# A change to a kernel

A Trainium2 kernel in raw Bass. Each change is traced through the code before it is run; then its result is given, and at the end why.

## The inputs

From the reference program:

~~~python
D_MODEL = 1024
BATCH = 1
SEQ = 1024
DEPTH = 1
CHUNK = 64
RET_HEADS = 8
RET_DQK = 64
RET_DV = 128
SB_HEADS = 8
SB_DH = 64
SB_BLOCK = 128
D_FF = 4 * D_MODEL
ROPE_BASE = 10000.0
EPS = 1e-6
RET_QK = RET_HEADS * RET_DQK
RET_V = RET_HEADS * RET_DV
SB_W = SB_HEADS * SB_DH
IN_SPLITS = (RET_QK, RET_QK, RET_V, RET_V, SB_W, SB_W, SB_W, D_MODEL, D_MODEL)
D_IN = 2 * RET_QK + 2 * RET_V + 3 * SB_W + 2 * D_MODEL
kernel_name = "hybrid_retention_stickbreaking_block"
_drawn_inputs = setup_inputs
def setup_inputs(seed: int = 0) -> dict:
    key = jax.random.key(seed)
    ks = jax.random.split(key, 18)
    nrm = jax.random.normal
    f32 = jnp.float32
    x = nrm(ks[0], (BATCH, SEQ, D_MODEL), f32)
    c = nrm(ks[1], (BATCH, D_MODEL), f32)
    offset = jax.random.randint(ks[2], (BATCH, 1), 0, 256, dtype=jnp.int32) * CHUNK
    positions = (offset + jnp.arange(SEQ, dtype=jnp.int32)[None, :]).astype(jnp.int32)
    ada_w = nrm(ks[3], (DEPTH, D_MODEL, 6 * D_MODEL), f32) * D_MODEL ** -0.5
    ada_b = 0.01 * nrm(ks[4], (DEPTH, 6 * D_MODEL), f32)
    pre_mix_g = 1.0 + 0.02 * nrm(ks[5], (DEPTH, D_MODEL), f32)
    post_mix_g = 1.0 + 0.02 * nrm(ks[6], (DEPTH, D_MODEL), f32)
    pre_ffn_g = 1.0 + 0.02 * nrm(ks[7], (DEPTH, D_MODEL), f32)
    post_ffn_g = 1.0 + 0.02 * nrm(ks[8], (DEPTH, D_MODEL), f32)
    w_in = nrm(ks[9], (DEPTH, D_MODEL, D_IN), f32) * D_MODEL ** -0.5
    ret_gn_g = 1.0 + 0.02 * nrm(ks[10], (DEPTH, RET_V), f32)
    w_ret_branch = nrm(ks[11], (DEPTH, RET_V, D_MODEL), f32) * RET_V ** -0.5
    w_sb_branch = nrm(ks[12], (DEPTH, SB_W, D_MODEL), f32) * SB_W ** -0.5
    w_out = nrm(ks[13], (DEPTH, D_MODEL, D_MODEL), f32) * D_MODEL ** -0.5
    w_ff1 = nrm(ks[14], (DEPTH, D_MODEL, D_FF), f32) * D_MODEL ** -0.5
    w_ff2 = nrm(ks[15], (DEPTH, D_FF, D_MODEL), f32) * D_FF ** -0.5
    return {"x": x, "c": c, "positions": positions, "ada_w": ada_w, "ada_b": ada_b,
            "pre_mix_g": pre_mix_g, "post_mix_g": post_mix_g, "pre_ffn_g": pre_ffn_g,
            "post_ffn_g": post_ffn_g, "w_in": w_in, "ret_gn_g": ret_gn_g,
            "w_ret_branch": w_ret_branch, "w_sb_branch": w_sb_branch, "w_out": w_out,
            "w_ff1": w_ff1, "w_ff2": w_ff2}
def setup_inputs(seed=0):
    import zlib
    import numpy as np
    out = dict(_drawn_inputs(seed))
    spreads = {}
    factors = {'ada_b': 3.199,
     'pre_mix_g': 3.441,
     'post_mix_g': 4.805,
     'pre_ffn_g': 53.121,
     'post_ffn_g': 81.11,
     'ret_gn_g': 60.729}
    for name, (base, spread) in spreads.items():
        noise = np.random.default_rng([zlib.crc32(name.encode()), seed]).standard_normal(out[name].shape)
        drawn = base * np.exp(spread * noise) if base else spread * noise
        out[name] = __import__('jax').numpy.asarray(drawn.astype(out[name].dtype))
    for name, factor in factors.items():
        out[name] = (out[name] * factor).astype(out[name].dtype)
    return out
~~~

## The kernel

This version passes the check below. Parts that the changes do not touch are left out, as marked.

~~~python
import math
from contextlib import ExitStack
import numpy as np
import concourse.bass as bass
from concourse import mybir
P = 128
D = 1024
S = 1024
T = S // P
KC = D // P
HALF = 512
CHUNK = 64
RET_HEADS, RET_DK, RET_DV = 8, 64, 128
SB_HEADS, SB_DH = 8, 64
D_FF = 4 * D
EPS = 1e-6
IN_SPLITS = (512, 512, 1024, 1024, 512, 512, 512, D, D)
PIECE = 2048
RAW = PIECE // 2
STICK_G, STICK_TILES = 2, 16
GATE_G, GATE_TILES = 2, 16
RET_G, RET_TILES = 4, 20
MERGE_G, MERGE_TILES = 4, 8
OUT_G, OUT_TILES = 8, 4
FF_G, FF_TILES = 8, 24
PC_STICK = 0
PC_GATE = PC_STICK + 3 * STICK_G
PC_RET = PC_GATE + 3 * GATE_G
PC_MERGE = PC_RET + 3 * RET_G
PC_OUT = PC_MERGE + 2 * MERGE_G
PC_FF = PC_OUT + OUT_G
PIECES = PC_FF + 4 * FF_G
TL_STICK = 1
TL_GATE = TL_STICK + STICK_G * STICK_TILES
TL_RET = TL_GATE + GATE_G * GATE_TILES
TL_MERGE = TL_RET + RET_G * RET_TILES
TL_OUT = TL_MERGE + MERGE_G * MERGE_TILES
TL_FF = TL_OUT + OUT_G * OUT_TILES
EA_STICK = 16
EA_GATE = EA_STICK + 16 * STICK_G
EA_RET = EA_GATE + 8 * GATE_G
EA_MERGE = EA_RET + 8 * RET_G
EA_OUT = EA_MERGE + 4 * MERGE_G
EA_FF = EA_OUT + OUT_TILES * OUT_G
EV_GATE = 0
EV_RET = EV_GATE + 8 * GATE_G
EV_MERGE = EV_RET + 12 * RET_G
EV_FF = EV_MERGE + 4 * MERGE_G
ADA_V = 8
RAW_STICK = 0
RAW_STICK_IT = 6 + 2 * ADA_V
RAW_GATE = RAW_STICK + STICK_G * RAW_STICK_IT
RAW_RET = RAW_GATE + 6 * GATE_G
RAW_MERGE = RAW_RET + 6 * RET_G
RAW_OUT = RAW_MERGE + 4 * MERGE_G
RAW_FF = RAW_OUT + 2 * OUT_G
C_C, C_PREMIX, C_PREFFN, C_ADAB, C_GN = 0, 8, 16, 24, 72
C_KDEC, C_ROW2, C_ROW, C_CHUNK, C_FREQ, C_END = 80, 88, 96, 104, 108, 140
MIX = [(c, slice(0, S)) for c in range(6)] + [(c, slice(th * HALF, (th + 1) * HALF)) for th in range(2) for c in (6, 7)]
STICK_TILE = ([("q", 0, 0), ("k", 0, 1)] + [("v", t, (2 + t) % 4) for t in range(4)] +
              [("q", 1, 1), ("k", 1, 3)] + [("v", t, 1 + 2 * (t % 2)) for t in range(4, 8)] +
              [("q", 0, 0), ("k", 0, 1), ("q", 1, 1), ("k", 1, 3)])
STICK_BESIDE = ({1: 6, 3: 7, 4: 8, 5: 9, 6: 10, 7: 11}, {3: 14, 7: 15})
ADA_ORDER = (1, 0, 2, 4, 3, 5)
TT = ((0, 0), (1, 0), (0, 1), (1, 1))
class Steps:
    def __init__(self, eng, sem):
        self.eng, self.sem, self.n, self.add = eng, sem, 0, None
    def __call__(self, instruction):
        self.n += 1
        instruction.then_inc(self.sem, 1)
        self.eng.wait_ge(self.sem, self.n if self.add is None else self.add + self.n)
    def enter(self, it, per):
        self.add, self.first, self.per = it * per, self.n, per
    def leave(self, turns):
        assert self.n - self.first == self.per, (self.n - self.first, self.per)
        self.n, self.add = self.first + turns * self.per, None
def build_block(nc, x, wstream, ada, ada_rows, smalls, pos, ident, maskd, dprime, adab, postg, out, m1_dram, mods, x2_dram):
    f32, f32r, bf16, i32 = mybir.dt.float32, mybir.dt.float32r, mybir.dt.bfloat16, mybir.dt.int32
    ALU, ACT = mybir.AluOpType, mybir.ActivationFunctionType
    ds = bass.ds
    ctx = ExitStack()
    with ctx:
        def sem(name):
            return ctx.enter_context(nc.semaphore(name))
        def sb(name, shape, dt, c=ctx):
            return c.enter_context(nc.sbuf_tensor(name, shape, dt))
# ... lines 88 to 95 left out
        ones = sb("ones", [P, 1], f32)
# ... lines 97 to 123 left out
        with ExitStack() as c:
            sbt_hi = sb("sbt_hi", [P, 4, S], f32r, c)
            sbt_lo = sb("sbt_lo", [P, 4, S], f32r, c)
            with ExitStack() as c2:
                qk_hi = sb("qk_hi", [P, 2, S], f32r, c2)
                qk_lo = sb("qk_lo", [P, 2, S], f32r, c2)
                vs = sb("vs", [P, T, 256], f32, c2)
                aT = sb("aT", [P, 2, S], f32, c2)
                sg = sb("sg", [P, 2, S], f32, c2)
                uu = sb("uu", [P, 2, S + 8], f32, c2)
                on = sb("on", [P, P], f32, c2)
                acc = sb("acc", [P, HALF], f32, c2)
                silu_c = sb("silu_c", [P, KC], f32, c2)
                id_b = sb("id_b", [P, P], bf16, c2)
                msk_b = sb("msk_b", [P, P], bf16, c2)
            with ExitStack() as c2:
                m1s = sb("m1s", [P, KC, S], f32, c2)
        with ExitStack() as c:
            r_hi = sb("r_hi", [P, KC, S], f32r, c)
            r_lo = sb("r_lo", [P, KC, S], f32r, c)
            with ExitStack() as c2:
# ... lines 145 to 161 left out
        def halves(ap):
            return ap.rearrange("p (a n) -> p a n", a=2)
        gT = qkT[:, :, :].rearrange("p (h a) n -> p h (a n)", h=2)
        ps = ctx.enter_context(nc.psum_tensor("ps", [P, 8, HALF], f32))
        pg = ps[:, 0:4, :]
        px = ps[:, 4:8, :]
# ... lines 168 to 170 left out
        def norm_bank(u):
            bank = u if u < 7 else 0 if u == 7 else 2 + (u - 8) % 5
            return ps[:, bank, :], 0 if u < 7 else 1 if u == 7 else u - 5 if u < 13 else u - 4
        def at_bank(u):
            first = u % 2 if u < 8 else 0
            return px[:, first:2, :].rearrange("p a n -> p (a n)")
        smalls_in, x_in0, x_in1, c_ready = sem("smalls_in"), sem("x_in0"), sem("x_in1"), sem("c_ready")
        raw_full = [sem("raw_full0"), sem("raw_full1")]
        zero_set = sem("zero_set")
        w_split = sem("w_split")
# ... lines 181 to 183 left out
        ada_acc = sem("ada_acc")
        ada_mm, ada_ev, mods_out = sem("ada_mm"), sem("ada_ev"), sem("mods_out")
# ... lines 186 to 190 left out
        z_done, sg_done, scan_done, a_done = sem("z_done"), sem("sg_done"), sem("scan_done"), sem("a_done")
# ... lines 192 to 210 left out
        def _(sp):
            def load(src, slot, after):
                if after is not None:
                    sp.wait_ge(*after)
                sp.dma_start(raw[:, slot, :], src).then_inc(raw_full[slot], 16)
            sp.dma_start(sm[:, :], smalls[:, :]).then_inc(smalls_in, 16)
            sp.dma_start(pos_i[:, :], pos[:, :]).then_inc(smalls_in, 16)
            sp.dma_start(id_f[:, :], ident[:, :]).then_inc(smalls_in, 16)
            sp.dma_start(msk_f[:, :], maskd[:, :]).then_inc(smalls_in, 16)
            xv = x.rearrange("(t p) d -> p t d", p=P)
            sp.dma_start(xs[:, 0:4, :], xv[:, 0:4, :]).then_inc(x_in0, 16)
            load(wstream[0, :, :], 0, None)
            load(wstream[1, :, :], 1, None)
            sp.dma_start(xs[:, 4:8, :], xv[:, 4:8, :]).then_inc(x_in1, 16)
            for n in range(ADA_V):
                sp.dma_start(ada_s[:, 2 * n:2 * n + 2, :],
                             ada[2 * n:2 * n + 2, :, :].rearrange("k p n -> p k n")).then_inc(ada_in[n], 16)
            load(wstream[2, :, :], 0, (w_split, 2))
            load(wstream[3, :, :], 1, (w_split, 4))
            with sp.Fori(0, STICK_G) as g:
                def weight(j, after):
                    load(wstream[ds(6 * g + j, 1), :, :].rearrange("a p n -> (a p) n"), j % 2, after)
                def ada_half_in(m, after):
                    load(ada_rows[ds(16 * g + m, 1), :, :].rearrange("a p n -> (a p) n"), m % 2, after)
                def row_out(sub, hv):
                    sp.wait_ge(ada_ev, 2 + 4 * g + 2 * sub + hv + 1)
                    sp.dma_start(mods[ds(2 * g + sub, 1), hv * HALF:(hv + 1) * HALF], acc[0:1, :]).then_inc(mods_out, 16)
                for m in range(16):
                    sub, n = divmod(m, 8)
                    if m == 8:
                        for j in (4, 5):
                            weight(j, (ada_acc, 16 * g + 3 + j))
                    if m == 12:
                        for j in (6, 7):
                            weight(j, (ada_acc, 16 * g + 5 + j))
                    after = {0: (w_split, 12 * g + 6), 1: (w_split, 12 * g + 8), 8: (w_split, 12 * g + 10), 9: (w_split, 12 * g + 12),
                             12: (w_split, 12 * g + 14), 13: (w_split, 12 * g + 16)}.get(m, (ada_acc, 16 * g + m - 1))
                    ada_half_in(m, after)
                    if n == 5:
                        row_out(sub, 0)
                    if m == 9:
                        row_out(0, 1)
                for j in (8, 9):
                    weight(j, (ada_acc, 16 * g + 7 + j))
                row_out(1, 1)
            with sp.Fori(PC_GATE + 2, PIECES) as n:
                for slot in range(2):
                    load(wstream[ds(2 * n + slot, 1), :, :].rearrange("a p n -> (a p) n"), slot,
                         (w_split, 4 * n + 2 * slot - 2))
            ov = out.rearrange("(t p) d -> p t d", p=P)
            for t in range(T):
                sp.wait_ge(fin_ready, t + 1)
                sp.dma_start(ov[:, t, :], y[:, t, :]).then_inc(out_done, 16)
            sp.wait_ge(out_done, 16 * T)
        @block.gpsimd
        def _(pool):
            def piece(n, use, slot, free):
                if free is not None:
                    pool.wait_ge(gemm_done, free)
                for h in range(2):
                    part = slice(h * RAW, (h + 1) * RAW)
                    pool.wait_ge(raw_full[h], 16 * use)
                    nc.gpsimd.tensor_tensor(w_hi[:, slot, part], raw[:, h, :], zero[:, 0:1].broadcast_to([P, RAW]), ALU.add).then_inc(w_split, 1)
                    pool.wait_ge(w_split, 4 * n + 2 * h + 1)
                    nc.gpsimd.tensor_tensor(w_lo[:, slot, part], raw[:, h, :], w_hi[:, slot, part].bitcast(f32),
                                            ALU.subtract).then_inc(w_split, 1)
            nc.gpsimd.memset(zero[:, :], 0.0).then_inc(zero_set, 1)
            pool.wait_ge(zero_set, 1)
            piece(0, 1, 0, TL_STICK)
            piece(1, 2, 1, TL_STICK)
            with pool.Fori(0, STICK_G) as g:
                for j, use, slot, free in ((2, 7, 0, 8), (3, 10, 0, 16), (4, 13, 1, 12)):
                    piece(3 * g + j, (RAW_STICK_IT // 2) * g + use, slot, TL_STICK + STICK_TILES * g + free)
            for j, free in ((2, 4), (3, 8), (4, 16), (5, 20)):
                piece(PC_GATE + j, RAW_GATE // 2 + j + 1, j % 2, TL_GATE + free)
            with pool.Fori(0, RET_G // 2) as g:
                for j, slot, free in ((0, 0, 0), (1, 1, 0), (2, 0, 8), (3, 1, 16), (4, 0, 20), (5, 1, 28)):
                    piece(PC_RET + 6 * g + j, RAW_RET // 2 + 6 * g + j + 1, slot,
                          TL_RET + 2 * RET_TILES * g + free)
            with pool.Fori(0, MERGE_G) as g:
                for j, slot, free in ((0, 0, -4), (1, 1, 0)):
# ... lines 292 to 300 left out
        def _(pe):
            def tile(outp, lhs, rhs, chunks, sem=gemm_done):
                for k in range(chunks):
                    (lh, ll), (rh, rl) = lhs(k), rhs(k)
                    nc.tensor.matmul(outp, lh, rh, start=(k == 0), stop=False)
                    nc.tensor.matmul(outp, lh, rl, start=False, stop=False)
                    last = nc.tensor.matmul(outp, ll, rh, start=False, stop=(k == chunks - 1))
                last.then_inc(sem, 1)
            def piece_T(n, slot, xh, xl, free, banks=pg, chunks=KC, cols=256, order=TT, sem=gemm_done):
                pe.wait_ge(w_split, 4 * n + 4)
                for j, (m, th) in enumerate(order):
                    if free(j) is not None:
                        pe.wait_ge(*free(j))
                    tile(banks[:, j % 4, :],
                         lambda k: tuple(w[:, slot, k * cols + m * P:k * cols + (m + 1) * P] for w in (w_hi, w_lo)),
                         lambda k: (xh[:, k, th * HALF:(th + 1) * HALF], xl[:, k, th * HALF:(th + 1) * HALF]),
                         chunks, sem)
            def piece_N(n, slot, xh, xl, free, chunks=KC, cols=256, after=None, tiles=range(T)):
                pe.wait_ge(w_split, 4 * n + 4)
                for t in tiles:
                    if free(t) is not None:
                        pe.wait_ge(*free(t))
                    tile(pg[:, t % 4, 0:cols],
                         lambda k: (xh[:, k, t * P:(t + 1) * P], xl[:, k, t * P:(t + 1) * P]),
                         lambda k: tuple(w[:, slot, k * cols:(k + 1) * cols] for w in (w_hi, w_lo)),
                         chunks)
                    if after:
                        after(t)
            pe.sem_inc(gemm_done, 1)
            pe.wait_ge(smalls_in, 64)
            def x_transposed(u):
                th, c = divmod(u, KC)
                pe.wait_ge(n1_x, 4 * (th + 1))
                bank, left = norm_bank(u)
                if left:
                    pe.wait_ge(ev_act, left)
                for q in range(4):
                    last = nc.tensor.transpose(bank[:, q * P:(q + 1) * P],
                                               xs[:, 4 * th + q, c * P:(c + 1) * P], id_f[:, :])
                last.then_inc(n1_tr, 1)
            for u in range(7):
                x_transposed(u)
            for v in range(2):
                pe.wait_ge(ada_sum, ADA_V * (v + 1))
                for c in range(KC):
                    last = nc.tensor.matmul(px[:, 3, v * KC + c:v * KC + c + 1], sg[:, v, c * P:(c + 1) * P],
                                            ones[:, 0:1], start=True, stop=True)
                last.then_inc(ada_mm, 1)
            for u in range(7, 16):
                x_transposed(u)
            def passes(outp, hi, lo, r_hi_, r_lo_, start, stop):
                nc.tensor.matmul(outp, hi, r_hi_, start=start, stop=False)
                nc.tensor.matmul(outp, hi, r_lo_, start=False, stop=False)
                return nc.tensor.matmul(outp, lo, r_hi_, start=False, stop=stop)
            def stick_pair(g, sub):
                G, base = 2 * g + sub, 32 * g + 16 * sub
                def scores(s):
# ... lines 358 to 363 left out
                    if s >= 2:
                        pe.wait_ge(sg_done, 2 * base + 2 * (s - 1))
                    for o in range(0, w, HALF):
                        n = min(HALF, w - o)
                        bank = pg[:, 2 * h + o // HALF, :]
                        passes(bank[:, 0:n], *(t[rows_, 0, i * P:(i + 1) * P] for t in (qk_hi, qk_lo)),
                               *(t[rows_, 1, o:o + n] for t in (qk_hi, qk_lo)), True, o + n < w)
                    nc.tensor.matmul(bank[:, n - P:n], id_b[:, :], msk_b[:, :], start=False, stop=True).then_inc(z_done, 1)
                def weights_transposed(u):
                    i, first = u // 2, (u % 2 if u < 8 else 0)
                    pe.wait_ge(a_done, base + u + 1)
                    if u >= 8:
                        pe.wait_ge(at_ready, base + u)
                    elif u >= 2:
                        pe.wait_ge(at_ready, base + u - 1)
                    for b in range(i + 1):
                        last = nc.tensor.transpose(px[:, first + b // 4, (b % 4) * P:(b % 4 + 1) * P],
                                                   sg[:, u % 2, b * P:(b + 1) * P], id_f[:, :])
                    last.then_inc(at_tr, 1)
                def times_v(u):
                    i, h = divmod(u, 2)
                    pe.wait_ge(at_ready, base + u + 1)
                    if h == 0 and i:
                        pe.wait_ge(on_ready, 8 * G + i)
                    e = slice((2 * sub + h) * SB_DH, (2 * sub + h + 1) * SB_DH)
                    for b in range(i + 1):
                        last = nc.tensor.matmul(px[:, 2, h * SB_DH:(h + 1) * SB_DH], aT[:, u % 2, b * P:(b + 1) * P],
                                                vs[:, b, e], start=(b == 0), stop=(b == i))
                    if h == 1:
                        last.then_inc(av_done, 1)
                def ada_row(hv):
                    pe.wait_ge(ada_acc, 8 * G + 4 * (hv + 1))
                    nc.tensor.matmul(px[0:1, 3, :], ones[:, 0:1], acc[:, :], start=True, stop=True).then_inc(ada_mm, 1)
                def beside(s, part):
                    if sub == 1 or s < 4:
                        per = 4 if sub == 0 else 2
                        j, first = (6, 14)[sub] + per * s // KC, per * s % KC + per // 2 * part
                        stick_tile(g, j, first, first + per // 2)
                    else:
                        stick_tile(g, 8 + s - 4, 4 * part, 4 * part + 4)
                for s in range(16 + 5):
                    if s < 16:
                        scores(s)
                    if s < 8:
                        beside(s, 0)
                    if 2 <= s < 18:
                        weights_transposed(s - 2)
                    if s < 8:
                        beside(s, 1)
                    if 3 <= s < 19:
                        times_v(s - 3)
                    if s == 5:
                        ada_row(0)
                    if s >= 6 and s % 2 == 0:
                        i = s // 2 - 3
                        pe.wait_ge(on_ready, 8 * G + i + 1)
                        if i == 0:
                            pe.wait_ge(ada_ev, 2 + 2 * G + 1)
                        else:
                            pe.wait_ge(sbt_ready, 16 * G + 2 * i)
                        nc.tensor.transpose(px[:, 3, 0:P], on[:, :], id_f[:, :]).then_inc(on_tr, 1)
                pe.wait_ge(sbt_ready, 16 * G + 16)
                ada_row(1)
            def stick_tile(g, j, k0=0, k1=KC):
                kind, tok, bank = STICK_TILE[j]
                piece = 1 if kind == "v" else 0 if j < 12 else 2
                slot, ea, low = piece % 2, EA_STICK + 16 * g, 8 * g
                if k0 == 0:
                    if j in (0, 2, 12):
                        pe.wait_ge(w_split, 4 * (3 * g + piece) + 4)
                    if j in (0, 2):
                        pe.wait_ge(n1_split, 16 if j == 0 else 32)
                    left = {4: (qk_low, low + 1), 5: (qk_low, low + 2), 6: (ev_act, ea + 6), 7: (ev_act, ea + 4), 8: (qk_low, low + 3),
                            9: (qk_low, low + 4), 10: (ev_act, ea + 9), 11: (ev_act, ea + 10), 14: (qk_low, low + 6)}.get(j)
                    if left:
                        pe.wait_ge(*left)
                for k in range(k0, k1):
                    if kind == "v":
                        l, r_ = ((a[:, k, tok * P:(tok + 1) * P] for a in (a_hi, a_lo)), (w[:, slot, k * 256:(k + 1) * 256] for w in (w_hi, w_lo)))
                    else:
                        m = "qk".index(kind)
                        l, r_ = ((w[:, slot, k * 256 + m * P:k * 256 + (m + 1) * P] for w in (w_hi, w_lo)),
                                 (a[:, k, tok * HALF:(tok + 1) * HALF] for a in (a_hi, a_lo)))
                    last = passes(pg[:, bank, 0:256 if kind == "v" else HALF], *l, *r_, k == 0, k == KC - 1)
                if k1 == KC:
                    last.then_inc(gemm_done, 1)
            with pe.Fori(0, STICK_G) as g:
                for j in range(6):
                    stick_tile(g, j)
                pe.wait_ge(ev_act, EA_STICK + 16 * g + 6)
                stick_pair(g, 0)
                stick_tile(g, 12)
                stick_tile(g, 13)
                pe.wait_ge(qk_low, 8 * g + 6)
                stick_pair(g, 1)
            for g in range(GATE_G):
                ea, ev = EA_GATE + 8 * g, EV_GATE + 8 * g
                n = PC_GATE + 3 * g
                piece_T(n, g % 2, a_hi, a_lo, lambda j: (ev_dve, ev - 3 + j) if g else None)
                piece_T(n + 1, 1 - g % 2, a_hi, a_lo, lambda j: (ev_act, ea + j + 1))
                piece_T(n + 2, g % 2, sbt_hi, sbt_lo, lambda j: (ev_act, ea + j + 5) if j < 4 else (ev_dve, ev + j - 3),
                        chunks=4, cols=HALF, order=tuple((m, th) for m in range(4) for th in range(2)))
            def ret_group(g, sub, it):
                ea, ev = EA_RET + 8 * g, EV_RET + 12 * g
                n = PC_RET + 3 * g
                def qk_transposed(i):
                    pe.wait_ge(rot_done, 8 * g + i + 1)
                    if i >= 2:
                        pe.wait_ge(qkT_ready, 8 * g + i - 1)
                    for m in range(2):
                        last = nc.tensor.transpose(px[:, i % 2, m * P:(m + 1) * P], qk[:, i, m * P:(m + 1) * P], id_f[:, :])
                    last.then_inc(qk_tr, 1)
# ... lines 476 to 478 left out
                def scores(i):
                    pe.wait_ge(qkT_ready, 8 * g + (8 if i == 0 else i + 1))
                    for h in range(2):
                        last = nc.tensor.matmul(s_banks[:, h, :], qkT[64 * h:64 * h + 64, i, P:2 * P],
                                                qkT[64 * h:64 * h + 64, i, 0:P], start=True, stop=True)
                    last.then_inc(s_done, 1)
                def g_steps(lo, hi):
                    for step in range(lo, hi):
                        (m, th), k = TT[step // KC], step % KC
                        out_ = pg[:, step // KC, :]
                        (wh, wl), (xh, xl) = ((a[:, sub, k * 256 + m * P:k * 256 + (m + 1) * P] for a in (w_hi, w_lo)),
                                              (a[:, k, th * HALF:(th + 1) * HALF] for a in (a_hi, a_lo)))
                        nc.tensor.matmul(out_, wh, xh, start=(k == 0), stop=False)
                        nc.tensor.matmul(out_, wh, xl, start=False, stop=False)
                        last = nc.tensor.matmul(out_, wl, xh, start=False, stop=(k == KC - 1))
                        if k == KC - 1:
                            last.then_inc(gemm_done, 1)
                pe.wait_ge(ev_act, ea + 8)
                pe.wait_ge(w_split, 4 * (n + 2) + 4)
                scores(0)
                for i in range(T):
                    if i < T - 1:
                        pe.wait_ge(kdec_done, 8 * g + i + 1)
                        if i:
                            pe.wait_ge(state_done, 7 * g + i)
                        nc.tensor.matmul(kv_bank, qk[:, i, P:2 * P], vr[:, i, :], start=True, stop=True).then_inc(kv_done, 1)
                    g_steps(3 * i, 3 * i + 1)
                    pe.wait_ge(st_ready, 8 * g + i + 1)
# ... lines 507 to 537 left out
            def h2_transposed(u):
                th, c = divmod(u, KC)
                pe.wait_ge(n2_x, 4 * (th + 1))
                if u >= 2:
                    pe.wait_ge(n2_sc, u - 1)
                for q in range(4):
                    src = xb[:, q, c * P:(c + 1) * P] if th else x_lo[:, 2 * q + c // 4, (c % 4) * P:(c % 4 + 1) * P]
                    last = nc.tensor.transpose(px[:, u % 2, q * P:(q + 1) * P], src, id_f[:, :])
                last.then_inc(n2_tr, 1)
            for p in range(OUT_G):
                if p in (0, 4):
                    pe.wait_ge(mix_lo, 8 if p == 0 else 10)
                def after(t):
                    idx = 4 * p + t % 4 - 16
                    if idx >= 8:
                        h2_transposed(idx - 8)
# ... lines 554 to 577 left out
                def hidden(t):
                    if t == 3:
                        pe.wait_ge(ff_lo, 8 * g + 10)
# ... lines 581 to 587 left out
        def _(act):
# ... lines 589 to 612 left out
                def high(j):
                    act.wait_ge(gemm_done, TL_STICK + STICK_TILES * g + j + 1)
                    kind, tok, bank = STICK_TILE[j]
                    if kind == "v":
                        nc.scalar.activation(vs[:, tok, :], pg[:, bank, 0:256], ACT.Copy).then_inc(ev_act, 1)
                    else:
                        nc.scalar.activation(qk_hi[:, "qk".index(kind), tok * HALF:(tok + 1) * HALF], pg[:, bank, :], ACT.Copy,
                                             scale=SB_DH ** -0.5 if kind == "q" else 1.0).then_inc(ev_act, 1)
# ... lines 621 to 701 left out
            def root_mean_square(src, mean, root, sem):
                own(nc.scalar.activation(scratch, src, ACT.Square, scale=D ** -0.5, accum_out=mean))
                nc.scalar.activation(root, mean, ACT.Sqrt, bias=tiny[:, 91:92]).then_inc(sem, 1)
            def square_y(t):
                act.wait_ge(ev_act, EA_OUT + (16 if t < 4 else 29 + t - 4))
                root_mean_square(y[:, t, :], tiny[:, t:t + 1], tiny[:, 16 + t:17 + t], y_root)
            def square_x2(t):
                act.wait_ge(x2_ready, t + 1)
                act.dma_start(x2_dram[:, t, :], y[:, t, :]).then_inc(x2_out, 16)
                root_mean_square(y[:, t, :], tiny[:, 8 + t:9 + t], tiny[:, 24 + t:25 + t], x2_root)
            def scale_h2(u):
                c = u % KC
                act.wait_ge(n2_tr, u + 1)
                if u >= 2:
                    act.wait_ge(n2_split, 2 * (u - 1))
                nc.scalar.activation(gate[:, u % 2, :], px[:, u % 2, :], ACT.Identity, bias=shift2[:, c:c + 1],
                                     scale=scale2[:, c:c + 1]).then_inc(n2_sc, 1)
# ... lines 719 to 744 left out
            for u in range(8, 16):
                scale_h2(u)
            act.dma_start(gtg2[:, :], mods[3:4, :].broadcast_to([P, D])).then_inc(rows2_in, 16)
            act.dma_start(xb[:, 0, :], adab[5:6, :].broadcast_to([P, D])).then_inc(rows2_in, 16)
            act.dma_start(xb[:, 1, :], postg[1:2, :].broadcast_to([P, D])).then_inc(rows2_in, 16)
            def ff_group(g):
                for j in range(8):
                    c, th = j % 4, j // 4
                    act.wait_ge(gemm_done, TL_FF + FF_TILES * g + j + 1)
                    nc.scalar.activation(tmp1[:, j % 2, :], pg[:, j % 4, :], ACT.Relu).then_inc(ev_act, 1)
                    act.wait_ge(ev_act, EA_FF + 8 * g + j + 1)
                    act.wait_ge(ff_lo, 8 * g + j + 1)
                    nc.scalar.activation(tmp2[:, j % 2, :], tmp1[:, j % 2, :], ACT.Square).then_inc(ff_sq, 1)
                    act.wait_ge(ff_sq, 8 * g + j + 1)
                    nc.scalar.activation(f_hi[:, c, th * HALF:(th + 1) * HALF], tmp2[:, j % 2, :], ACT.Copy).then_inc(ff_hi, 1)
# ... lines 760 to 771 left out
        def _(dve):
            own = Steps(dve, dve_own)
            V = nc.vector
# ... lines 775 to 785 left out
            dve.wait_ge(c_ready, 1)
            V.tensor_tensor(silu_c[:, :], silu_c[:, :], sm[:, C_C:C_C + KC], ALU.mult).then_inc(c_ready, 1)
            dve.wait_ge(c_ready, 2)
            def norm_x(th):
                dve.wait_ge(n1_root, th + 1)
                a = 4 * th
                own(V.reciprocal(tiny[:, 24 + a:28 + a], tiny[:, 16 + a:20 + a]))
                for i in range(a, a + 4):
                    V.tensor_scalar(xs[:, i, :], xs[:, i, :], tiny[:, 24 + i:25 + i], None, ALU.mult).then_inc(n1_x, 1)
            norm_x(0)
            for i in range(T):
# ... lines 797 to 806 left out
            pi = float(np.nextafter(np.float32(math.pi), np.float32(0)))
            V.tensor_scalar(ang[:, :, :], ang[:, :, :], pi, -pi, ALU.min, ALU.max).then_inc(ang_ready, 1)
            dve.wait_ge(ang_ready, 1)
            V.scalar_tensor_tensor(angk[:, :, :], ang[:, :, :], -1.0, ang[:, :, :], ALU.mult, ALU.max).then_inc(ang_ready, 1)
            norm_x(1)
            for n in range(2 * ADA_V):
# ... lines 813 to 816 left out
                if k == 0:
                    V.tensor_scalar(sums, ada_s[:, n, :], silu_c[:, 0:1], None, ALU.mult).then_inc(ada_sum, 1)
                else:
                    dve.wait_ge(ada_sum, n)
                    V.scalar_tensor_tensor(sums, ada_s[:, n, :], silu_c[:, k:k + 1], sums, ALU.mult, ALU.add).then_inc(ada_sum, 1)
            dve.wait_ge(ada_mm, 2)
            own(V.tensor_tensor(scale1[:, :], px[:, 3, 0:KC], sm[:, C_ADAB + 8:C_ADAB + 16], ALU.add))
            V.scalar_tensor_tensor(scale1[:, :], scale1[:, :], 1.0, sm[:, C_PREMIX:C_PREMIX + KC], ALU.add, ALU.mult).then_inc(ada_ev, 1)
            V.tensor_tensor(shift1[:, :], px[:, 3, KC:2 * KC], sm[:, C_ADAB:C_ADAB + 8], ALU.add).then_inc(ada_ev, 1)
            for u in range(16):
                th, c = divmod(u, KC)
                cols = slice(th * HALF, (th + 1) * HALF)
                dve.wait_ge(ev_act, u + 1)
                V.tensor_copy(a_hi[:, c, cols], hf[:, u % 2, :]).then_inc(n1_split, 1)
                dve.wait_ge(n1_split, 2 * u + 1)
                V.tensor_tensor(a_lo[:, c, cols], hf[:, u % 2, :], a_hi[:, c, cols].bitcast(f32), ALU.subtract).then_inc(n1_split, 1)
            def ada_step(g, sub, n):
                m, slot = 8 * sub + n, n % 2
                dve.wait_ge(raw_full[slot], 16 * ((RAW_STICK_IT // 2) * g + 3 + m // 2 + max(0, m // 4 - 1)))
                if n % 4:
                    dve.wait_ge(ada_acc, 16 * g + m)
                elif n:
                    dve.wait_ge(mods_out, 64 * g + 32 * sub + 16)
                for e in range(2):
                    k = 2 * (n % 4) + e
                    part = raw[:, slot, e * HALF:(e + 1) * HALF]
                    if e:
                        dve.wait_ge(ada_half, 16 * g + m + 1)
                    if k == 0:
                        last = V.tensor_scalar(acc[:, :], part, silu_c[:, 0:1], None, ALU.mult)
                    else:
                        last = V.scalar_tensor_tensor(acc[:, :], part, silu_c[:, k:k + 1], acc[:, :], ALU.mult, ALU.add)
                    last.then_inc((ada_half, ada_acc)[e], 1)
            def stick_pair(g, sub, low):
                G, base = 2 * g + sub, 32 * g + 16 * sub
                def ada_row(hv):
                    dve.wait_ge(ada_mm, 2 + 2 * G + hv + 1)
                    V.tensor_copy(acc[0:1, :], px[0:1, 3, :]).then_inc(ada_ev, 1)
                for s in range(22):
                    if s == 6:
                        ada_row(0)
                    if s >= 5 and s % 2 == 1 and s <= 19:
                        i = (s - 5) // 2
                        dve.wait_ge(av_done, 8 * G + i + 1)
                        if i:
                            dve.wait_ge(on_tr, 8 * G + i)
                        V.tensor_copy(on[:, :], px[:, 2, 0:P]).then_inc(on_ready, 1)
                    if s >= 7 and s % 2 == 1:
                        i = (s - 7) // 2
                        dve.wait_ge(on_tr, 8 * G + i + 1)
                        hi, lo = (t[:, ds(G, 1), i * P:(i + 1) * P].rearrange("p a n -> p (a n)") for t in (sbt_hi, sbt_lo))
                        V.tensor_copy(hi, px[:, 3, 0:P]).then_inc(sbt_ready, 1)
                        dve.wait_ge(sbt_ready, 16 * G + 2 * i + 1)
                        V.tensor_tensor(lo, px[:, 3, 0:P], hi.bitcast(f32), ALU.subtract).then_inc(sbt_ready, 1)
                    if s < 4:
                        ada_step(g, sub, s)
                    if 9 <= s < 13:
                        ada_step(g, sub, s - 5)
                    if s < 16:
                        w, b = (s // 2 + 1) * P, s % 2
                        prod = uu[:, b, S - w:S][:, ::-1]
                        dve.wait_ge(sg_done, 2 * base + 2 * s + 2)
                        V.tensor_tensor_scan(prod, prod, prod, 1.0, ALU.mult, ALU.bypass).then_inc(scan_done, 1)
                        dve.wait_ge(scan_done, base + s + 1)
                        V.tensor_tensor(sg[:, b, 0:w], sg[:, b, 0:w], uu[:, b, S - w + 1:S + 1], ALU.mult).then_inc(a_done, 1)
                    j = STICK_BESIDE[sub].get(s)
                    if j and STICK_TILE[j][0] != "v":
                        low(j)
                ada_row(1)
                dve.wait_ge(mods_out, 64 * g + 32 * sub + 32)
            with dve.Fori(0, STICK_G) as g:
                def low(j):
                    dve.wait_ge(ev_act, EA_STICK + 16 * g + j + 1)
                    kind, tok, bank = STICK_TILE[j]
                    m, cols = "qk".index(kind), slice(tok * HALF, (tok + 1) * HALF)
                    V.scalar_tensor_tensor(qk_lo[:, m, cols], pg[:, bank, :], 1.0 if m else SB_DH ** -0.5,
                                           qk_hi[:, m, cols].bitcast(f32), ALU.mult, ALU.subtract).then_inc(qk_low, 1)
# ... lines 894 to 901 left out
            own(V.scalar_tensor_tensor(scale2[:, :], scale2[:, :], 1.0, sm[:, C_PREFFN:C_PREFFN + KC], ALU.add, ALU.mult))
            V.tensor_tensor(shift2[:, :], shift2[:, :], sm[:, C_ADAB + 24:C_ADAB + 32], ALU.add).then_inc(cols_ready, 1)
            for g in range(GATE_G):
                for j in range(8):
# ... lines 906 to 910 left out
            def ret_group(g, sub, it):
                tl, ev = TL_RET + RET_TILES * g, EV_RET + 12 * g
                def psum4(i):
                    return pg[:, i % 4, 0:256].rearrange("p (a h d) -> p a h d", a=4, h=2)
                for i in range(T):
# ... lines 916 to 923 left out
                    V.tensor_tensor(dst[:, :, 0, :], dst[:, :, 0, :], tmp[:, :, 0, :], ALU.subtract)
                    V.tensor_tensor(dst[:, :, 1, :], dst[:, :, 1, :], tmp[:, :, 1, :], ALU.add).then_inc(rot_done, 1)
                    dve.wait_ge(rot_done, 8 * g + i + 1)
                for i in range(T):
# ... lines 928 to 935 left out
                def stats(i):
                    dve.wait_ge(o_copied, 8 * g + i + 1)
                    for h in range(2):
                        last = V.bn_stats(st6[:, h, i, :], qk[:, i, h * P:(h + 1) * P])
                    return last
                dve.wait_ge(dp_in[sub], 16 * (it + 1))
                for i in range(T):
# ... lines 943 to 946 left out
                    if i < T - 1:
# ... lines 948 to 950 left out
                        else:
# ... lines 952 to 954 left out
                            V.scalar_tensor_tensor(state[:, i % 2, :], state[:, (i - 1) % 2, :], sm[:, ds(C_CHUNK + g, 1)], kv_bank,
                                                   ALU.mult, ALU.add).then_inc(state_done, 1)
                    if i:
                        stats(i - 1)
# ... lines 959 to 966 left out
                for h in range(2):
                    V.tensor_scalar(tiny[:, 32 + 8 * h:40 + 8 * h], mv[:, h, :, 1], sm[:, ds(C_ROW2 + 2 * g + h, 1)], EPS,
                                    ALU.mult, ALU.add).then_inc(rvar_ready, 1)
                dve.wait_ge(rroot_done, g + 1)
                own(V.reciprocal(tiny[:, 64:80], tiny[:, 48:64]))
# ... lines 972 to 985 left out
                def low(u):
                    th, h = divmod(u, 2)
                    cols = slice(th * HALF, (th + 1) * HALF)
                    dve.wait_ge(r_hi_done, 4 * g + u + 1)
                    hi, lo = (t[:, ds(2 * g + h, 1), cols].rearrange("p a n -> p (a n)") for t in (r_hi, r_lo))
                    V.tensor_tensor(lo, wide[:, u % 2, :], hi.bitcast(f32), ALU.subtract).then_inc(r_lo_done, 1)
# ... lines 992 to 1009 left out
            def merge(g, after=None):
                for j in range(4):
                    m, th = TT[j]
                    cols = slice(th * HALF, (th + 1) * HALF)
                    dst = m1[:, 2 * g + m, cols] if isinstance(g, int) else m1[:, ds(2 * g + m, 1), cols].rearrange("p a n -> p (a n)")
                    dve.wait_ge(gemm_done, TL_MERGE + MERGE_TILES * g + 4 + j + 1)
                    dve.wait_ge(ev_act, EA_MERGE + 4 * g + j + 1)
                    V.tensor_tensor(gate[:, j % 2, :], pg[:, j % 4, :], gate[:, j % 2, :], ALU.mult).then_inc(ev_dve, 1)
                    dve.wait_ge(ev_dve, EV_MERGE + 4 * g + j + 1)
                    V.tensor_tensor(dst, dst, gate[:, j % 2, :], ALU.add).then_inc(gl_mm, 1)
                    if after:
                        after(j)
            def split_mixed(lo, hi):
                for u in range(lo, hi):
                    c, cols = MIX[u]
                    dve.wait_ge(mix_hi, u + 1)
                    V.tensor_tensor(a_lo[:, c, cols], m1[:, c, cols], a_hi[:, c, cols].bitcast(f32), ALU.subtract).then_inc(mix_lo, 1)
# ... lines 1027 to 1034 left out
            def x_tile(t):
                return x_lo[:, 2 * t:2 * t + 2, :] if t < 4 else x_hi[:, 2 * t - 8:2 * t - 6, :] if t < 7 else halves(xb[:, 3, :])
            def add_y(t):
                dve.wait_ge(y_root, t + 1)
                own(V.reciprocal(tiny[:, 32 + t:33 + t], tiny[:, 16 + t:17 + t]))
                own(V.scalar_tensor_tensor(halves(y[:, t, :]), halves(y[:, t, :]), tiny[:, 32 + t:33 + t], gtg1, ALU.mult, ALU.mult))
                if t in (0, 4, 7):
                    dve.wait_ge(*{0: (x_in[0], 64), 4: (x_in[1], 48), 7: (x_in[2], 16)}[t])
                V.tensor_tensor(halves(y[:, t, :]), halves(y[:, t, :]), x_tile(t), ALU.add).then_inc(x2_ready, 1)
            def norm_x2(t):
                dve.wait_ge(x2_root, t + 1)
                dve.wait_ge(x2_ready, t + 1)
                own(V.reciprocal(tiny[:, 40 + t:41 + t], tiny[:, 24 + t:25 + t]))
                if t == 4:
                    dve.wait_ge(gemm_done, TL_FF)
                V.tensor_scalar(halves(xb[:, t - 4, :]) if t >= 4 else x_tile(t), halves(y[:, t, :]),
                                tiny[:, 40 + t:41 + t], None, ALU.mult).then_inc(n2_x, 1)
            def split_h2(u):
                th, c = divmod(u, KC)
                cols = slice(th * HALF, (th + 1) * HALF)
                dve.wait_ge(n2_sc, u + 1)
                V.tensor_copy(r_hi[:, c, cols], gate[:, u % 2, :]).then_inc(n2_split, 1)
                dve.wait_ge(n2_split, 2 * u + 1)
                V.tensor_tensor(r_lo[:, c, cols], gate[:, u % 2, :], r_hi[:, c, cols].bitcast(f32), ALU.subtract).then_inc(n2_split, 1)
# ... lines 1059 to 1070 left out
            def finish(t):
                dve.wait_ge(fin_root, t + 1)
                dve.wait_ge(ev_dve, EV_FF + 16 * (FF_G - 1) + 8 + t + 1)
                own(V.reciprocal(tiny[:, 32 + t:33 + t], tiny[:, 16 + t:17 + t]))
                own(V.scalar_tensor_tensor(y[:, t, :], y[:, t, :], tiny[:, 32 + t:33 + t], gtg2[:, :], ALU.mult, ALU.mult))
                if t % 4 == 0:
                    dve.wait_ge(fin_x2[t // 4], 16)
                x2 = xb[:, t, :] if t < 4 else rl_f[:, t - 4, :]
                V.tensor_tensor(y[:, t, :], y[:, t, :], x2, ALU.add).then_inc(fin_ready, 1)
# ... lines 1080 to 1099 left out
    def tall(w, *cols):
        block = np.concatenate([w[:, a:a + n] for a, n in cols], axis=1)
        return block.reshape(KC, P, 256).transpose(1, 0, 2).reshape(P, PIECE)
    def flat(w, row, col):
        return w[row:row + HALF, col:col + HALF].reshape(4, P, HALF).transpose(1, 0, 2).reshape(P, PIECE)
# ... lines 1105 to 1136 left out
def kernel(x, c, positions, ada_w, ada_b, pre_mix_g, post_mix_g, pre_ffn_g, post_ffn_g,
# ... lines 1138 to 1140 left out
    A = lambda a: np.asarray(a)
# ... lines 1142 to 1165 left out
    args = [nc.dram_tensor(k, v.shape, mybir.dt.from_np(v.dtype), kind="ExternalInput").ap() for k, v in ins.items()]
    args.append(nc.dram_tensor("out", (S, D), mybir.dt.float32, kind="ExternalOutput").ap())
    for name, shape in (("m1_dram", (P, KC, S)), ("mods", (4, D)), ("x2_dram", (P, T, D))):
        args.append(nc.dram_tensor(name, shape, mybir.dt.float32).ap())
# ... lines 1170 to 1173 left out
~~~

## The check

Each version is built for the chip and then run in the instruction-level simulator with its race detector on. The run must end, and the outputs must be finite and agree with the reference within bounds. A version can fail by a data race, a semaphore race, a deadlock, NaN or inf, wrong values, a read of memory that it has not written, or a refusal by the build. The simulator fills memory that was never written with NaN and refuses most reads of bytes that still belong to an earlier tile.

## Change 1, to the kernel above

~~~diff
--- before.py
+++ after.py
@@ -132,7 +132,7 @@
                 sg = sb("sg", [P, 2, S], f32, c2)
                 uu = sb("uu", [P, 2, S + 8], f32, c2)
                 on = sb("on", [P, P], f32, c2)
-                acc = sb("acc", [P, HALF], f32, c2)
+                acc = sb("acc", [P, 2, HALF], f32, c2)
                 silu_c = sb("silu_c", [P, KC], f32, c2)
                 id_b = sb("id_b", [P, P], bf16, c2)
                 msk_b = sb("msk_b", [P, P], bf16, c2)
@@ -234,24 +234,20 @@
                     load(ada_rows[ds(16 * g + m, 1), :, :].rearrange("a p n -> (a p) n"), m % 2, after)
                 def row_out(sub, hv):
                     sp.wait_ge(ada_ev, 2 + 4 * g + 2 * sub + hv + 1)
-                    sp.dma_start(mods[ds(2 * g + sub, 1), hv * HALF:(hv + 1) * HALF], acc[0:1, :]).then_inc(mods_out, 16)
+                    sp.dma_start(mods[ds(2 * g + sub, 1), hv * HALF:(hv + 1) * HALF], acc[0:1, hv, :]).then_inc(mods_out, 16)
                 for m in range(16):
                     sub, n = divmod(m, 8)
                     if m == 8:
                         for j in (4, 5):
                             weight(j, (ada_acc, 16 * g + 3 + j))
-                    if m == 12:
-                        for j in (6, 7):
-                            weight(j, (ada_acc, 16 * g + 5 + j))
-                    after = {0: (w_split, 12 * g + 6), 1: (w_split, 12 * g + 8), 8: (w_split, 12 * g + 10), 9: (w_split, 12 * g + 12),
-                             12: (w_split, 12 * g + 14), 13: (w_split, 12 * g + 16)}.get(m, (ada_acc, 16 * g + m - 1))
+                    after = {0: (w_split, 12 * g + 6), 1: (w_split, 12 * g + 8), 8: (w_split, 12 * g + 10), 9: (w_split, 12 * g + 12)}.get(m, (ada_acc, 16 * g + m - 1))
                     ada_half_in(m, after)
-                    if n == 5:
+                    if n == 7:
                         row_out(sub, 0)
                     if m == 9:
                         row_out(0, 1)
-                for j in (8, 9):
-                    weight(j, (ada_acc, 16 * g + 7 + j))
+                for j in range(6, 10):
+                    weight(j, (ada_acc, 16 * g + 9 + j) if j < 8 else (w_split, 12 * g + 2 * j - 2))
                 row_out(1, 1)
             with sp.Fori(PC_GATE + 2, PIECES) as n:
                 for slot in range(2):
@@ -279,7 +275,7 @@
             piece(0, 1, 0, TL_STICK)
             piece(1, 2, 1, TL_STICK)
             with pool.Fori(0, STICK_G) as g:
-                for j, use, slot, free in ((2, 7, 0, 8), (3, 10, 0, 16), (4, 13, 1, 12)):
+                for j, use, slot, free in ((2, 7, 0, 8), (3, 12, 0, 16), (4, 13, 1, 12)):
                     piece(3 * g + j, (RAW_STICK_IT // 2) * g + use, slot, TL_STICK + STICK_TILES * g + free)
             for j, free in ((2, 4), (3, 8), (4, 16), (5, 20)):
                 piece(PC_GATE + j, RAW_GATE // 2 + j + 1, j % 2, TL_GATE + free)
@@ -393,7 +389,7 @@
                         last.then_inc(av_done, 1)
                 def ada_row(hv):
                     pe.wait_ge(ada_acc, 8 * G + 4 * (hv + 1))
-                    nc.tensor.matmul(px[0:1, 3, :], ones[:, 0:1], acc[:, :], start=True, stop=True).then_inc(ada_mm, 1)
+                    nc.tensor.matmul(px[0:1, 3, :], ones[:, 0:1], acc[:, hv, :], start=True, stop=True).then_inc(ada_mm, 1)
                 def beside(s, part):
                     if sub == 1 or s < 4:
                         per = 4 if sub == 0 else 2
@@ -412,6 +408,10 @@
                         beside(s, 1)
                     if 3 <= s < 19:
                         times_v(s - 3)
+                    if sub == 0 and s in (17, 18):
+                        if s == 17:
+                            pe.wait_ge(sg_done, 2 * base + 30)
+                        stick_tile(g, 12 + s - 17)
                     if s == 5:
                         ada_row(0)
                     if s >= 6 and s % 2 == 0:
@@ -452,8 +452,6 @@
                     stick_tile(g, j)
                 pe.wait_ge(ev_act, EA_STICK + 16 * g + 6)
                 stick_pair(g, 0)
-                stick_tile(g, 12)
-                stick_tile(g, 13)
                 pe.wait_ge(qk_low, 8 * g + 6)
                 stick_pair(g, 1)
             for g in range(GATE_G):
@@ -831,27 +829,26 @@
                 dve.wait_ge(n1_split, 2 * u + 1)
                 V.tensor_tensor(a_lo[:, c, cols], hf[:, u % 2, :], a_hi[:, c, cols].bitcast(f32), ALU.subtract).then_inc(n1_split, 1)
             def ada_step(g, sub, n):
+                sums = acc[:, n // 4, :]
                 m, slot = 8 * sub + n, n % 2
-                dve.wait_ge(raw_full[slot], 16 * ((RAW_STICK_IT // 2) * g + 3 + m // 2 + max(0, m // 4 - 1)))
+                dve.wait_ge(raw_full[slot], 16 * ((RAW_STICK_IT // 2) * g + 3 + m // 2 + sub))
                 if n % 4:
                     dve.wait_ge(ada_acc, 16 * g + m)
-                elif n:
-                    dve.wait_ge(mods_out, 64 * g + 32 * sub + 16)
                 for e in range(2):
                     k = 2 * (n % 4) + e
                     part = raw[:, slot, e * HALF:(e + 1) * HALF]
                     if e:
                         dve.wait_ge(ada_half, 16 * g + m + 1)
                     if k == 0:
-                        last = V.tensor_scalar(acc[:, :], part, silu_c[:, 0:1], None, ALU.mult)
+                        last = V.tensor_scalar(sums, part, silu_c[:, 0:1], None, ALU.mult)
                     else:
-                        last = V.scalar_tensor_tensor(acc[:, :], part, silu_c[:, k:k + 1], acc[:, :], ALU.mult, ALU.add)
+                        last = V.scalar_tensor_tensor(sums, part, silu_c[:, k:k + 1], sums, ALU.mult, ALU.add)
                     last.then_inc((ada_half, ada_acc)[e], 1)
             def stick_pair(g, sub, low):
                 G, base = 2 * g + sub, 32 * g + 16 * sub
                 def ada_row(hv):
                     dve.wait_ge(ada_mm, 2 + 2 * G + hv + 1)
-                    V.tensor_copy(acc[0:1, :], px[0:1, 3, :]).then_inc(ada_ev, 1)
+                    V.tensor_copy(acc[0:1, hv, :], px[0:1, 3, :]).then_inc(ada_ev, 1)
                 for s in range(22):
                     if s == 6:
                         ada_row(0)
@@ -868,10 +865,6 @@
                         V.tensor_copy(hi, px[:, 3, 0:P]).then_inc(sbt_ready, 1)
                         dve.wait_ge(sbt_ready, 16 * G + 2 * i + 1)
                         V.tensor_tensor(lo, px[:, 3, 0:P], hi.bitcast(f32), ALU.subtract).then_inc(sbt_ready, 1)
-                    if s < 4:
-                        ada_step(g, sub, s)
-                    if 9 <= s < 13:
-                        ada_step(g, sub, s - 5)
                     if s < 16:
                         w, b = (s // 2 + 1) * P, s % 2
                         prod = uu[:, b, S - w:S][:, ::-1]
@@ -879,6 +872,8 @@
                         V.tensor_tensor_scan(prod, prod, prod, 1.0, ALU.mult, ALU.bypass).then_inc(scan_done, 1)
                         dve.wait_ge(scan_done, base + s + 1)
                         V.tensor_tensor(sg[:, b, 0:w], sg[:, b, 0:w], uu[:, b, S - w + 1:S + 1], ALU.mult).then_inc(a_done, 1)
+                    if s < 8:
+                        ada_step(g, sub, s)
                     j = STICK_BESIDE[sub].get(s)
                     if j and STICK_TILE[j][0] != "v":
                         low(j)
~~~

### Trace

1. Hunks in order.
- `acc` grows from `[P, HALF]` to `[P, 2, HALF]`, 2 KiB more per partition.
- SP: `row_out` reads `acc[0:1, hv, :]` and moves from n=5 to n=7. Weights 6 and 7 move behind all 16 ada loads. Weights 6, 7 wait on `ada_acc`, and 8, 9 on `w_split`.
- Pool: piece 3g+3 uses raw count 12 instead of 10.
- PE: `ada_row` reads `acc[:, hv, :]`. Tiles 12 and 13 move into pair 0 at s=17, 18, behind `sg_done >= 2*base+30` (PSUM banks 0, 1).
- DVE: `ada_step` uses half `n // 4`, loses its `mods_out` wait, and runs at s=0..7 after the scan and product.

2. Raw loads per slot: do the counts still name the right load? Before the loop each slot gets 2. In trip g, above 11g: m=0/1 is 3, 2/3 is 4, 4/5 is 5, 6/7 is 6, weights 4/5 are 7, m=8/9 is 8, 10/11 is 9, 12/13 is 10, 14/15 is 11, weights 6/7 are 12, weights 8/9 are 13. That is 11 per trip, equal to `RAW_STICK_IT // 2` = 22/2. DVE waits `3 + m // 2 + sub`: m=0 gives 3, m=7 gives 6, m=8 gives 8, m=15 gives 11. Pool has 7, 12, 13. All agree.

3. Is a raw slot overwritten before it is read?
- Piece n ends half 0 at `w_split` 4n+2 and half 1 at 4n+4. Loads m=0, 1 wait 12g+6, 12g+8 (piece 3g+1).
- Weights 4, 5 wait `ada_acc` 16g+7, 16g+8, so m=6 and m=7 are used up. Loads m=8, 9 wait 12g+10, 12g+12 (piece 3g+2).
- Loads m=12, 13 now fall to `16g + m - 1` = 16g+11, 16g+12, which cover m=10, 11.
- Weights 6, 7 wait 16g+15, 16g+16, covering m=14, 15. Weights 8, 9 wait `12g + 2*j - 2` = 12g+14, 12g+16, piece 3g+3's two halves.
- Each DMA on a slot thus follows use of the previous one, so two DMAs in flight never share a `raw_full` count.
- After g=1 the next loop starts at n=8 with 4·8-2=30, piece 7's half 0. It fits.

4. The removed wait `mods_out >= 64g + 32*sub + 16` protected the single `acc` from being rewritten at n=4. Now n=0..3 write half 0 and n=4..7 write half 1. Could n=4 hit half 1 while the previous pair's row DMA still reads it? `stick_pair` ends with `dve.wait_ge(mods_out, 64 * g + 32 * sub + 32)`: for g=0, sub=0 that is 32, both halves in full. For g=1, sub=1 it is 128, all eight halves. The full sum cannot be met with one DMA missing, and the next pair's DMA waits for `ada_ev` produced after this wait. Both halves are free at the start of each pair.

5. Does PE read half 0 while DVE overwrites it? PE waits `ada_acc >= 8G+4`, the end of n=3; steps n=4..7 touch half 1 only. DVE copies back after `ada_mm >= 2+2G+1`. The row DMA waits on `ada_ev`. For half 1, PE waits 8G+8 and DVE waits 2+2G+2. Inside a half, each read of `acc` has an `ada_half` or `ada_acc` wait before it: n=5 waits 16g+m, e=1 waits 16g+m+1. At n=4, k=0 does not read `acc`. Same-engine read after write is covered.

6. Can SP block the loads that DVE needs? In pair 0 SP issues load 7 after `ada_acc` 16g+6 (DVE s=5), then `row_out(0, 0)` waits `ada_ev` 2+4g+1 (DVE s=6). That copy needs PE's `ada_row(0)` at s=5, whose own wait needs only the sums finished at DVE s=3. Load 7 is already issued when DVE reaches step 7. Next weights 4, 5 go after DVE s=7, then loads 8, 9, then `row_out(0, 1)` waits for DVE's copy at pair end. Loads 8, 9 need piece 3g+2, whose Pool wait is TL_STICK+16g+8: tiles 0..7, issued by PE s=3. No cycle.
 In pair 1, load 10 follows that row; load 15 waits 16g+14 (DVE s=5); `row_out(1, 0)` follows. Weights 6, 7 wait for DVE s=6, 7. Weight 8 waits for piece 3g+3, whose Pool wait of 16 tiles is met when PE finishes tile 15 at s=7. `row_out(1, 1)` then runs and frees DVE's last wait. The chain ends.

7. Tile 12 at PE s=17: it waits `w_split >= 12g+12`, piece 3g+2. That needs weights 4, 5 (DVE s=7) and tiles 0..7. Nothing in this needs PE beyond s=5 or DVE beyond s=7, so PE is not waiting on itself. The added `sg_done >= 2*base+30` is already implied by `weights_transposed(15)`, which waited `a_done >= base+16`.

8. PSUM: are banks 0 and 1 free? s=14 has h=0, banks 0 and 1; its two `sg_done` steps bring the count to 2·base+30. s=15 uses banks 2, 3. Tile 12 writes bank 0 and tile 13 bank 1, so an ACT reader of s=15 is elsewhere. Value transposes use px (banks 4..7). The accumulation group in each bank starts with `k == 0` and no other group is open there. Closed.

9. `qk_hi` and `qk_lo`: the `high(12)` shown waits for tile 12's `gemm_done`; matmuls complete in program order per the Trainium skill's page "TensorE: Matmul & The Clock Gate", so scores(15) has finished reading. DVE's `low(12)` waits `ev_act`. Pair 1 still waits `qk_low >= 8g+6`, counting lows 0, 1, 6, 7, 12, 13, which also frees banks 0 and 1. The ACT call sites of `high(12)` are left out; tile order and `gemm_done` numbers are unchanged (12 and 13 after 11), so their counts still match.

10. Weight slot reuse: piece 3g+2 is in slot 0. Piece 3g+3 waits for 16 tiles, so tiles 12..15 have read it. Piece 3g+4 overwrites slot 1, last used by tiles 8..11, and waits for free 12.

11. DVE move: does `ada_step` after the product delay anything circularly? Step s=7 needs load 7, which needs `ada_acc` 16g+6 from s=5. `low(6)` at s=1 and `low(7)` at s=3 follow; PE tiles 8, 9 wait qk_low low+3, low+4, later than DVE s=3 at most. DVE needs only `sg_done` for s=0..3 there. PE scores(2), scores(3) are issued before tile 8's waits at s=4. No cycle.

12. Space and placement: `acc` adds 2 KiB per partition, moving `silu_c`, `id_b` and `msk_b` up. The sibling tensors at lines 97 to 123 and 145 to 161 are left out, so neither the total nor what shares those bytes in the prologue can be formed. New shapes: `acc[0:1, hv, :]` is `[1, 512]` for the DMA and `[P, 512]` as the matmul's moving operand, one bank of output. Legal. No printed use of `acc[:, :]` remains.

13. Weighing: no printed line gives a fault. The riskiest new access is n=4's unguarded write of `acc[:, 1, :]`, closed by the pair-end wait on `mods_out` 64g+32·sub+32. Next is tile 12 in bank 0, closed by `sg_done` 2·base+30. What remains is the unseen placement after the 2 KiB growth. The forecast is a pass.

Verdict before the run: it passes the check (chance of passing: 85 in 100).

### Result

The version passed the check.

## Why change 1 passed

A near version deadlocked:

~~~text
DeadlockException: Deadlock detected!
simulate(): machine quiescent with 14 timeline(s) still parked — deadlock:
  Core 0: DVE waits for SP, SP waits for PL, PL waits for PE, PE waits for DVE.
  The program has branches, so an instruction said to be still to come may never run.
  Core 0: DVE is stuck at I-8401 (TensorScalarPtr, kernel.py:847): raw_full0 (Sem104) is 160 and must be >= 176. SP I-88 (DMACopy, kernel.py:215) adds 16 on each pass of its loop, and SP is stuck in that loop at I-10114; 11 more instructions would add to it.
[cut]
~~~

From that version to this one:

~~~diff
--- before.py
+++ after.py
@@ -241,9 +241,5 @@
                         for j in (4, 5):
                             weight(j, (ada_acc, 16 * g + 3 + j))
-                    if m == 12:
-                        for j in (6, 7):
-                            weight(j, (ada_acc, 16 * g + 5 + j))
-                    after = {0: (w_split, 12 * g + 6), 1: (w_split, 12 * g + 8), 8: (w_split, 12 * g + 10), 9: (w_split, 12 * g + 12),
-                             12: (w_split, 12 * g + 14), 13: (w_split, 12 * g + 16)}.get(m, (ada_acc, 16 * g + m - 1))
+                    after = {0: (w_split, 12 * g + 6), 1: (w_split, 12 * g + 8), 8: (w_split, 12 * g + 10), 9: (w_split, 12 * g + 12)}.get(m, (ada_acc, 16 * g + m - 1))
                     ada_half_in(m, after)
                     if n == 7:
@@ -251,6 +247,6 @@
                     if m == 9:
                         row_out(0, 1)
-                for j in (8, 9):
-                    weight(j, (ada_acc, 16 * g + 7 + j))
+                for j in range(6, 10):
+                    weight(j, (ada_acc, 16 * g + 9 + j) if j < 8 else (w_split, 12 * g + 2 * j - 2))
                 row_out(1, 1)
             with sp.Fori(PC_GATE + 2, PIECES) as n:
@@ -280,5 +276,5 @@
             piece(1, 2, 1, TL_STICK)
             with pool.Fori(0, STICK_G) as g:
-                for j, use, slot, free in ((2, 7, 0, 8), (3, 10, 0, 16), (4, 13, 1, 12)):
+                for j, use, slot, free in ((2, 7, 0, 8), (3, 12, 0, 16), (4, 13, 1, 12)):
                     piece(3 * g + j, (RAW_STICK_IT // 2) * g + use, slot, TL_STICK + STICK_TILES * g + free)
             for j, free in ((2, 4), (3, 8), (4, 16), (5, 20)):
@@ -836,5 +832,5 @@
                 sums = acc[:, n // 4, :]
                 m, slot = 8 * sub + n, n % 2
-                dve.wait_ge(raw_full[slot], 16 * ((RAW_STICK_IT // 2) * g + 3 + m // 2 + max(0, m // 4 - 1)))
+                dve.wait_ge(raw_full[slot], 16 * ((RAW_STICK_IT // 2) * g + 3 + m // 2 + sub))
                 if n % 4:
                     dve.wait_ge(ada_acc, 16 * g + m)
~~~

The easiest thing to break was the wait cycle made by running `ada_step` on every one of s=0..7. In pair 1, n=4..7 are m=12..15.

In the near version, m=12 waited on `w_split` 12g+14, which is piece 3g+3's first half. Pool splits that piece only after 16 tiles. Tile 15 spans s=4..7 of PE's pair 1. From s=5 on, PE needs DVE's s=5: `times_v(2)` waits `on_ready` 8*G+1, likely the PE wait in the cycle. DVE stood at s=4 waiting for m=12.

The message fits. For g=0, `3 + m // 2 + max(0, m // 4 - 1)` is 11, so 176 is needed. Slot 0 had ten loads, weight 6 the last, which gives 160. The printed cycle is DVE, SP, PL, PE.

This version lets m=12 and 13 wait on `ada_acc` 16g+11 and 16g+12, which DVE itself has already produced. Weights 6 and 7 follow m=15, so piece 3g+3 no longer stands before any load that pair 1's DVE steps need. The counts `sub` and `use` 12 match that order.

The kernel before the change kept the early weights safely, because n=4..7 ran at s=9..12, after PE could finish tile 15. The rule that decides is the code's own wait graph.

On a chip. No chip run of this version is shown, and a pass in the simulator leaves that open.

The trace in hindsight. The forecast was right. Step 6 decided it: it follows loads 10 to 15, weights 6 to 9 and `row_out` to the end with no cycle, and steps 2 and 3 supply the counts. Step 7 is false where it says that nothing there needs PE beyond s=5: DVE runs `ada_step` of s=7 after its scan, which waits `sg_done` 2·base+16 and so needs PE's scores(7), and its s=7 copy waits for `av_done` and `on_tr` from PE's s=6. Its conclusion holds, since s=7 is still before s=17. The "only" of step 11 is too narrow: at s=0..3 DVE also waits `raw_full` for loads 0 to 3. Step 13 names the n=4 write of `acc[:, 1, :]` as the riskiest access, while the near run shows the load order to be the fragile place; step 6 had already closed it. Step 8 (which banks each score uses, the ACT reads), step 9 (the call sites of `high(12)`) and step 12 (placement after growth) rested in part on left-out lines; the pass settles these for the simulator only.

To carry over. When a consumer's steps are moved earlier in a software-pipelined loop, follow each load they need through the loader's in-order queue, and check that no wait in front of it depends on work the consumer enables only later.
